# A change to a kernel

A Trainium2 kernel in Tile. Each change is traced through the code before it is run; then its result is given, and at the end why.

## The inputs

From the reference program:

~~~python
D_MODEL = 1024
BATCH = 1
SEQ = 256
DEPTH = 2
GRID_W = 64
CTX_LEN = 256
D_CONV = 512
CONV_K = 31
D_SSD = 512
SSD_HEADDIM = 64
SSD_HEADS = D_SSD // SSD_HEADDIM
SSD_GROUPS = 2
SSD_STATE = 128
SSD_CONV_K = 5
SSD_CHUNK = 128
D_BC = SSD_GROUPS * SSD_STATE
D_XBC = D_SSD + 2 * D_BC
D_MIX = D_CONV + D_SSD
D_IN = 2 * D_CONV + D_SSD + D_XBC + 2 * SSD_HEADS
MOE_GROUPS = 4
MOE_PER_GROUP = 4
N_EXPERTS = MOE_GROUPS * MOE_PER_GROUP
MOE_TOPK = 2
EXPERT_FF = 256
RMS_EPS = 1e-6
LN_EPS = 1e-5
DEPTH_2 = 4
CHUNK = 64
N_MIXERS = 3
EPS = 1e-6
N_FOX = (DEPTH_2 + 2) // 3
N_S5 = (DEPTH_2 + 1) // 3
N_POOL = DEPTH_2 // 3
FOX_HEADS = 16
FOX_HEAD_DIM = D_MODEL // FOX_HEADS
Q_BLOCK = 128
FOX_IN = 3 * D_MODEL + FOX_HEADS
FORGET_BIAS_CENTER = 3.0
S5_GROUP = 16
S5_GROUPS = D_MODEL // S5_GROUP
S5_STATE = 64
S5_DT_MIN = 1e-3
S5_DT_MAX = 1e-1
POOL_WINDOWS = (2, 4, 8, 16)
POOL_GROUPS = len(POOL_WINDOWS)
POOL_WIDTH = D_MODEL // POOL_GROUPS
F32 = jnp.float32
def setup_inputs(seed=0):
    out = dict(first_inputs(seed))
    for name, value in second_inputs(seed + 1).items():
        if name != "x":
            out[name + "_2"] = value
    return out
def setup_inputs(seed=0):
    import zlib
    import numpy as np
    out = dict(_drawn_inputs(seed))
    spreads = {}
    factors = {'g_mix': 3.019,
     'conv_ln_g': 5.606,
     'conv_ln_b': 5.427,
     'ssd_conv_b': 7.797,
     'd_skip': 64.0,
     'ssd_norm_g': 8.363,
     'b_router_group': 39.857,
     'b_router_expert': 27.828,
     's5_a_re_2': 64.0,
     's5_b_re_2': 2.92,
     's5_b_im_2': 2.849,
     's5_c_re_2': 2.9,
     's5_c_im_2': 2.858,
     'pool_b_2': 8.0,
     'g_ffn': 4.906,
     'conv_b': 2.727}
    for name, (base, spread) in spreads.items():
        noise = np.random.default_rng([zlib.crc32(name.encode()), seed]).standard_normal(out[name].shape)
        drawn = base * np.exp(spread * noise) if base else spread * noise
        out[name] = jnp.asarray(drawn.astype(out[name].dtype))
    for name, factor in factors.items():
        out[name] = (out[name] * factor).astype(out[name].dtype)
    return out
~~~

## The kernel

This version passes the check below. Parts that the changes do not touch are left out, as marked.

~~~python
from contextlib import ExitStack
import concourse.bass as bass
import concourse.tile as tile
from concourse import mybir
from concourse._compat import with_exitstack
F32 = mybir.dt.float32
F32R = mybir.dt.float32r
I32 = mybir.dt.int32
BF16 = mybir.dt.bfloat16
AF = mybir.ActivationFunctionType
ALU = mybir.AluOpType
AX = mybir.AxisListType
PSUM = bass.MemoryType.PSUM
P = 128
D = 1024
KC = D // P
T = 256
# ... lines 18 to 22 left out
N_EXP = 16
class Net:
    def __init__(self, ctx, tc, inp, out):
        self.ctx, self.tc, self.nc, self.i, self.out = ctx, tc, tc.nc, inp, out
        self.cp = ctx.enter_context(tc.tile_pool(name="consts", bufs=1))
# ... lines 28 to 30 left out
    def mm(self, out, a, b, start, stop):
        return self.nc.tensor.matmul(out, a, b, start=start, stop=stop, skip_group_check=True)
    def mm3(self, out, wh, wl, xh, xl, start, stop):
        self.mm(out, wh, xh, start, False)
        self.mm(out, wh, xl, False, False)
        self.mm(out, wl, xh, False, stop)
    def split(self, hi, lo, src, lo_eng=None):
        self.nc.scalar.activation(hi, src, AF.Copy)
        (lo_eng or self.nc.vector).tensor_tensor(lo, src, hi.bitcast(F32), op=ALU.subtract)
    def wpool(self, c, raw, w):
        self.wp = c.enter_context(self.tc.tile_pool(name="weights", bufs=1))
        self.wbufs = raw, w
    def raw(self, src, a, n):
        r = self.wp.tile([P, a, n], F32, name="raw", tag="raw", bufs=self.wbufs[0])
        self.nc.sync.dma_start(r, src)
        return r
    def piece(self, src, shape, lo_eng=None, pool=None):
        p, n = pool or (self.wp, self.wbufs[1])
        wh = p.tile([P] + shape, F32R, name="wh", tag="wh", bufs=n)
        wl = p.tile([P] + shape, F32R, name="wl", tag="wl", bufs=n)
        self.split(wh, wl, src, lo_eng)
        return wh, wl
# ... lines 53 to 93 left out
    def rstd(self, r, ps, n, eps=0):
        self.nc.scalar.activation(r, ps, AF.Sqrt, bias=self.eps[:, eps:eps + 1], scale=1.0 / n)
        self.nc.vector.reciprocal(r, r)
    def roots(self, after):
        with self.tc.issue_after(after.ins):
            self.nc.scalar.activation(self.root1, self.eps[:, 0:1], AF.Sqrt)
    def block1(self):
        nc, tc, i = self.nc, self.tc, self.i
        with ExitStack() as c1:
# ... lines 103 to 113 left out
            with tc.tile_pool(name="big", bufs=1) as self.big:
# ... lines 115 to 118 left out
            with tc.tile_pool(name="big1", bufs=1) as big:
# ... lines 120 to 129 left out
            self.b8p = self.ctx.enter_context(tc.tile_pool(name="b8", bufs=1, side="right"))
            self.moe1()
    def mixed(self, l):
        with ExitStack() as c2:
            self.tmp = c2.enter_context(self.tc.tile_pool(name="tmp", bufs=1))
            self.pm = c2.enter_context(self.tc.tile_pool(name="pm", bufs=8, space=PSUM))
# ... lines 136 to 159 left out
        with self.tc.high_priority(offset=-60):
# ... lines 161 to 164 left out
    def params(self, l):
        t = self.c1p.tile([P, VEC], F32, name=f"pv{l}")
        self.nc.sync.dma_start(t, self.i[f"vec{l}"][:, 0:VEC])
        r, at = {}, 0
# ... lines 169 to 175 left out
    def ada(self, l):
        nc, i = self.nc, self.i
        w = i["w_ada"][l].rearrange("(k p) n -> p k n", p=P)
        AD, A, rows = self.AD[l], self.A[l], self.adar
        def turn(b):
            pv = self.PV[l]
            pt = self.pm.tile([P, 4, P], F32, name="adat", tag=self.mmtag)
            for j in range(4):
                nc.tensor.transpose(pt[:, j], rows[:, j], self.ident)
            pt = pt.rearrange("p j (a r) -> p a j r", r=32)
            o = AD[:, 16 * b:16 * b + 16].rearrange("p (a j) s -> p a j s", j=4)
            for a in range(4):
                nc.vector.tensor_tensor(o[:, a], pt[:, a, :, 0:2], pv["b_ada"][:, 16 * b + 4 * a:16 * b + 4 * a + 4, None].to_broadcast([P, 4, 2]), op=ALU.add)
            if b != 1:
                n, at, gn = (0, 8, "g_mix") if b == 0 else (1, 32, "g_ffn")
                nc.vector.scalar_tensor_tensor(A[:, n], AD[:, at:at + 8], 1.0, pv[gn][:, :, None].to_broadcast([P, 8, 2]),
                                               op0=ALU.add, op1=ALU.mult)
# ... lines 193 to 261 left out
    def mixer(self, l):
        nc, i = self.nc, self.i
        last = l == 1
        NS = 1 if last else 2
        NX = T * NS
# ... lines 267 to 288 left out
        bc = lambda t: t[:, None, :].to_broadcast([P, 4, 16])
# ... lines 290 to 295 left out
        nc.vector.tensor_tensor(dta, dt, bc(a), op=ALU.mult)
        l0 = [True] + 17 * [False]
        def proj(r, n):
# ... lines 299 to 303 left out
            wh, wl = self.piece(r, [KC, P])
# ... lines 305 to 326 left out
        rows = self.decays(dta, NS)
# ... lines 328 to 359 left out
        ws, ps = {}, {}
# ... lines 361 to 470 left out
    def conv_norm(self, l, cz, NX):
        nc, pv = self.nc, self.PV[l]
        t = lambda n: self.tmp.tile([P, NX], F32, name=n, tag="t2", bufs=self.t2b)
        pm = self.pm.tile([P, NX], F32, name="mu", tag="mm")
# ... lines 475 to 477 left out
        nc.scalar.activation(mu, pm, AF.Copy, scale=1.0 / 512)
# ... lines 479 to 481 left out
        ps = self.pm.tile([P, NX], F32, name="ssq", tag="mm")
# ... lines 483 to 490 left out
        self.rstd(r, ps, 512, eps=1)
# ... lines 492 to 497 left out
    def decays(self, dta, NS):
        nc, tmp, pm = self.nc, self.tmp, self.pm
# ... lines 500 to 503 left out
        rows = []
        for s in range(NS):
# ... lines 506 to 508 left out
            rows.append(tmp.tile([P, 2, 2, P], F32R, name="rt", tag="rt", bufs=2))
# ... lines 510 to 535 left out
    def ssd(self, l, xbc, xdt, cz, dt, dta, rows, NS, ssq, conv, cnorm):
        nc, pv, tmp, pm = self.nc, self.PV[l], self.tmp, self.pm
# ... lines 538 to 540 left out
        st = self.b16("st", F32)
# ... lines 542 to 545 left out
        def states():
            pw = pm.tile([P, 2, 16], F32, name="pw", tag="mm")
            self.mm(pw[:, 0, 0:8], self.GT, dta[:, 2, 0:8], True, False)
            self.mm(pw[:, 0, 0:8], self.ones, dta[:, 3, 0:8], False, False)
            self.mm(pw[:, 1, 0:8], self.GT, dta[:, 3, 0:8], False, False)
            self.mm(pw[:, 0, 8:16], self.LT, dta[:, 2, 8:16], False, False)
            self.mm(pw[:, 1, 8:16], self.LT, dta[:, 3, 8:16], False, False)
            self.mm(pw[:, 1, 8:16], self.ones, dta[:, 2, 8:16], False, True)
            wst = tmp.tile([P, 2, 16], F32, name="wst")
            nc.scalar.activation(wst, pw, AF.Exp)
            nc.vector.tensor_tensor(wst, wst, dt[:, 2:4], op=ALU.mult)
            yield
            for j in (2, 3):
                pt = pm.tile([P, 512], F32, name="ptx", tag="mm")
                js = slice(j * P, j * P + P)
                for c in range(4):
                    nc.tensor.transpose(pt[:, c * P:c * P + P], xbc[:, c, js], self.ident)
                for d in range(2):
                    nc.vector.tensor_tensor(hd(xw[:, j - 2, d]), hd(pt), wst[:, j - 2, 8 * d:8 * d + 8, None].to_broadcast([P, 8, 64]), op=ALU.mult)
                pb = pm.tile([P, 2, P], F32, name="ptb", tag="mm")
                for g in range(2):
                    nc.tensor.transpose(pb[:, g], xbc[:, 4 + g, js], self.ident)
                nc.scalar.activation(bt[:, j - 2], pb, AF.Copy)
                yield
            for d in range(2):
                ph = pm.tile([P, 512], F32, name="ph", tag="mm")
                for g in range(2):
                    gs = slice(g * T, g * T + T)
                    for j in range(2):
                        self.mm(ph[:, gs], bt[:, j, g], xw[:, j, d, gs], j == 0 and g == 0, j == 1)
                nc.scalar.activation(h0[:, d], ph, AF.Copy)
                yield
        def finish(s, c):
            sl = slice(s * T, s * T + T)
            y = xbc[:, c, sl]
            done = nc.gpsimd.tensor_tensor(y, y, cz[:, 4 + c, sl], op=ALU.mult)
# ... lines 582 to 604 left out
        def head(n, s, c, e):
# ... lines 606 to 627 left out
            py = pm.tile([P, T], F32, name="py", tag="mm")
            for b, (j, d, cols_) in enumerate(((0, 0, slice(0, 2)), (1, 1, slice(2, 4)), (0, 1, 4), (1, 0, 5))):
                for q in range(2):
                    at = slice(b % 2 * P, b % 2 * P + P) if b > 1 else slice(0, T)
# ... lines 632 to 636 left out
        live, n, before = [], 0, states()
        todo = [(s, c, e) for s in reversed(range(NS)) for c in range(4) for e in range(2)]
        half = len(todo) // 2
        sums = []
        while todo or live or later:
            if todo:
                live.insert(0, head(n, *todo.pop(0)))
            live = [g for g in live if next(g, self) is not self]
# ... lines 645 to 664 left out
        for _ in cnorm:
# ... lines 666 to 681 left out
    def moe0(self, cap):
        nc, tc = self.nc, self.tc
        NS, NT, TC = 2, 2 * T, 4
        with ExitStack() as c2:
# ... lines 686 to 693 left out
            def rows(k, pt):
# ... lines 695 to 760 left out
            for e in range(N_EXP + 1):
                if e < N_EXP:
                    gh, gl = ahead
# ... lines 764 to 769 left out
                    _, sidx, wcol, _, _ = self.slot[e // 4]
# ... lines 771 to 798 left out
            for m in added(14):
# ... lines 800 to 802 left out
                done = self.mm(self.ssq, self.ones, sq, m == 0, m == KC - 1)
# ... lines 804 to 836 left out
    def moe1(self):
        nc, tc = self.nc, self.tc
        NT, TC, G, cap = T, 2, 4, 64
        with ExitStack() as c2, ExitStack() as c3:
# ... lines 841 to 847 left out
                def tile(shape, dt, name, tag=None, bufs=1):
                    tag = tag or name
                    if tag == "ph":
                        tag, bufs = "gu", 2
                    return (pa if tag in ("gu", "py") else pb).tile(shape, dt, name=name, tag=tag, bufs=bufs)
# ... lines 853 to 865 left out
            def rows(k, pt):
# ... lines 867 to 901 left out
            acc, ohts = [], []
            def added(p):
                wcol = self.slot[3][2][:, p % 2:p % 2 + 1]
                def part(m):
                    for q in range(2):
                        self.mm(acc[m], y[0][:, q, m * P:m * P + P], ohts[p % 2], p == 6 and q == 0 and m % 2 == 0, p == 7 and q == 1)
# ... lines 908 to 922 left out
            for p in range(N_EXP // 2 + 1):
                if p < N_EXP // 2:
                    g, n = divmod(p, 2)
                    if n == 0 and g < 3:
                        onehot()
                        gts.append(tmp.tile([P, KC, G * cap], F32, name="gt", tag="gt", bufs=2))
                    if p < 6:
                        _, sidx, wcol, _, _ = self.slot[g]
# ... lines 931 to 935 left out
                if p == 7:
                    c3.close()
                    pc = c2.enter_context(tc.tile_pool(name="pacc", bufs=1, space=PSUM))
                    banks = [pc.tile([P, 2, T], F32, name=f"acc{m}") for m in range(KC // 2)]
                    acc = [banks[m // 2][:, m % 2] for m in range(KC)]
# ... lines 941 to 959 left out
    def ahead(self, srcs):
        nc = self.nc
        n, have, two = [0], [], [None]
        def load(src):
# ... lines 964 to 974 left out
            else:
                h = a // 2
                rs = [self.wp.tile([P, h, c], F32, name=t, tag=t, bufs=self.wbufs[1]) for t in ("wh", "wl")]
# ... lines 978 to 987 left out
        for _ in range(12):
# ... lines 989 to 1021 left out
        py = pe.tile([P, 2, 512], F32, name="py", bufs=1)
# ... lines 1023 to 1029 left out
    def tail(self, acc, part, tmp, pe):
        nc, V = self.nc, self.V
# ... lines 1032 to 1049 left out
        nc.scalar.activation(r, self.rs1, AF.Copy, scale=EPS)
# ... lines 1051 to 1058 left out
        self.nc.scalar.activation(h, src, AF.Copy, scale=wcol)
# ... lines 1060 to 1069 left out
    def gathered(self, t, o, cap, pe):
        nc = self.nc
        gh, gl = o[:, 0], o[:, 1]
# ... lines 1073 to 1080 left out
    def expert(self, xh, xl, n, ws, tmp, pe, put, rare=None, early=None, ahead=False):
        nc = self.nc
        def part(w, shape, src):
            if rare is None:
                return self.piece(src, shape)
            r, h, l = (t.rearrange("p (a b) -> p a b", b=shape[-1]) if len(shape) > 1 else t for t in rare)
            nc.sync.dma_start(r, w)
            self.split(h, l, r)
            return h, l
        bank = dict(tag="px", bufs=self.pxb) if rare else {}
        gu = pe.tile([P, 2, 256], F32, name="gu", **(bank or dict(tag="gu", bufs=2)))
        rs, ready = early or [None, None], {}
        half = lambda q, b: part(ws[q][:, 4 * b:4 * b + 4], [4, 256], None if rare else rs[q][:, 4 * b:4 * b + 4])
        for q in range(2):
            if rare is None and rs[q] is None:
                rs[q] = self.raw(ws[q], KC, 256)
            for b in range(2):
                wh, wl = ready.pop((q, b), None) or half(q, b)
# ... lines 1099 to 1119 left out
        py = pe.tile([P, 2, 512], F32, name="py", bufs=1)
        for q in range(2):
            qs = slice(512 * q, 512 * q + 512)
            wh, wl = part(ws[2][:, :, qs], [2, 512], None if rare else rd[:, :, qs])
# ... lines 1124 to 1128 left out
    def spare(self, t, ws):
        rs = [t[:, q] for q in range(2)]
# ... lines 1131 to 1153 left out
    def routed(self, l, NS, f, rows, tmp, pr, nf, xs):
# ... lines 1155 to 1162 left out
        def each(k, xh, xl):
# ... lines 1164 to 1170 left out
        self.mod = self.modulated(l, 1, NS, f, each, xs)
        pl = self.turned(pl, 20, TC, pr, tmp, "ph")
        lg = tmp.tile([P, TC, 20], F32, name="lg")
        nc.vector.tensor_tensor(lg, pl[:, :, 0:20], br[:, None, :].to_broadcast([P, TC, 20]), op=ALU.add)
        nc.vector.tensor_tensor(lg, lg, pl[:, :, 20:40], op=ALU.add)
        return lg
    def route(self, TC, lg, tmp, pr):
# ... lines 1178 to 1181 left out
        b16 = lambda t: t[:, :, :, None].to_broadcast([P, TC, 4, 4])
        tt = lambda o, a, b, op: nc.vector.tensor_tensor(o, a, b, op=op)
# ... lines 1184 to 1186 left out
        rest = t16("p2")
        nc.vector.scalar_tensor_tensor(rest, o1, -1e30, e, op0=ALU.mult, op1=ALU.add)
        _, o2 = self.first_max(rest, "u", tmp, [TC, 4, 4])
        top, sel, kk, comb = t16("s4"), t16("sel"), t16("kk"), t16("comb")
# ... lines 1191 to 1201 left out
        tt(kk, o2, b16(og), ALU.mult)
        todo = [1]
        def weights():
            if not todo:
                return
            todo.pop()
            ge, gs = t4("ge"), tmp.tile([P, TC], F32, name="gs")
            tt(ge, g, gm[:, :, None].to_broadcast([P, TC, 4]), ALU.subtract)
# ... lines 1210 to 1213 left out
            tt(ee, e, b16(m1), ALU.subtract)
# ... lines 1215 to 1222 left out
            tt(es, es, gs[:, :, None].to_broadcast([P, TC, 4]), ALU.mult)
            tt(comb, ee, b16(es), ALU.mult)
        return place, f16(comb), f16(kk), weights
    def slots(self, cap, TC, r, tmp, pr, pairs=False):
        nc = self.nc
        place, comb, kk, weights = r
        FAR = 1 << 20
        G = N_EXP // 4
# ... lines 1231 to 1235 left out
        nc.gpsimd.tensor_copy(c[:, :, :, 1], ip[:, :, None].to_broadcast([P, TC, N_EXP]))
# ... lines 1237 to 1242 left out
        nc.vector.tensor_copy(c[:, :, :, 3], kk)
        self.slot = []
        for g in range(4):
# ... lines 1246 to 1248 left out
            for j in range(TC):
                nc.vector.tensor_tensor(ohr[:, j], place[:, j, gs, None].to_broadcast([P, G, cap]),
                                        slf[:, None, :cap].to_broadcast([P, G, cap]), op=ALU.is_equal)
            if TC == 2:
                nc.scalar.activation(oh, ohr, AF.Copy)
# ... lines 1254 to 1268 left out
            at = None
            if g == 3:
                at = t("at")
                nc.vector.tensor_tensor(at, row, far, op=ALU.add)
            nc.vector.scalar_tensor_tensor(row, row, 2.0, v[:, :, 3], op0=ALU.mult, op1=ALU.add)
            nc.vector.tensor_tensor(sidx, row, far, op=ALU.add)
            self.slot.append((gidx, sidx, wcol, ohr, at))
            if g == 0:
                yield
                weights()
                rest = tmp.tile([P, TC, N_EXP], F32, name="rest", tag="t2", bufs=self.t2b)
                nc.vector.tensor_copy(c[:, :, :, 4], comb)
                nc.vector.tensor_tensor(rest, comb, c[:, :, :, 4], op=ALU.subtract)
                nc.vector.tensor_copy(c[:, :, :, 5], rest)
                nc.vector.tensor_tensor(rest, rest, c[:, :, :, 5], op=ALU.subtract)
                nc.vector.tensor_copy(c[:, :, :, 6], rest)
# ... lines 1285 to 1302 left out
    def homeless(self, cap, TC, r, tmp):
        nc = self.nc
        place, comb, kk, _ = r
# ... lines 1306 to 1311 left out
        nc.vector.tensor_tensor(r, kk, row[:, :, None].to_broadcast([P, TC, N_EXP]), op=ALU.add)
# ... lines 1313 to 1318 left out
    def block2(self):
        nc, tc, i = self.nc, self.tc, self.i
        with ExitStack() as c1:
            self.tmp = c1.enter_context(tc.tile_pool(name="tmp2", bufs=1))
            def banks(n=8):
                self.nbank = n
                return tc.tile_pool(name="pm2", bufs=1, space=PSUM, reuse_waits="tile")
            with banks() as self.pm:
                with tc.high_priority(offset=-400):
                    self.enter2()
                with tc.tile_pool(name="s5p", bufs=1) as self.sp:
                    steps = self.s5_setup()
                    def aside(n=3):
                        with tc.high_priority(offset=-100):
                            for _ in range(n):
                                next(steps, None)
                    self.fox(0, self.V["ffn"][0], aside)
                    aside(1000)
# ... lines 1337 to 1344 stand in the diff
                self.ffn(2, self.V["mix"][3])
                self.fox(1, self.V["ffn"][3])
                self.last()
    def bank(self, shape, dt=F32):
        return self.pm.tile(shape, dt, name="mm", tag="mm", bufs=self.nbank)
    def acc(self):
        b = [self.bank([P, 2, T]) for _ in range(KC // 2)]
        return [b[m // 2][:, m % 2] for m in range(KC)]
    def b8(self, name, dt=F32R):
        return self.b8p.tile([P, KC, T], dt, name=name, tag="b8", bufs=4)
    def setup2(self):
        nc, i = self.nc, self.i
        o = self.cp.tile([P, 106], F32, name="cols")
        nc.sync.dma_start(o, i["vec2"])
        self.V = dict(mix=[o[:, 8 * q:8 * q + 8] for q in range(4)], ffn=[o[:, 32 + 8 * q:40 + 8 * q] for q in range(4)],
                      final=o[:, 64:72], g1=o[:, 72:80], d=o[:, 80:88], pb=o[:, 88:96], ps=o[:, 96:104])
        self.V["gg"] = self.cp.tile([P, KC], F32, name="gg")
        nc.vector.tensor_tensor(self.V["gg"], self.V["g1"], self.V["mix"][0], op=ALU.mult)
        self.bf = o[0:16, 104:106]
    def enter2(self):
        nc = self.nc
        for k in range(KC):
            x = self.x[:, k]
            nc.scalar.activation(x, x, AF.Copy, scale=self.V["g1"][:, k:k + 1])
            nc.gpsimd.tensor_tensor(x, x, self.rs1, op=ALU.mult)
    def rstd2(self, ps):
        r = self.tmp.tile([P, T], F32, name="rstd", tag="rstd", bufs=2)
# ... lines 1372 to 1388 stand in the diff
            nc.gpsimd.tensor_tensor(sq, sq, self.sq, op=ALU.add)
        if k == KC - 1:
            self.sq = self.sq, sq
        else:
            self.sq = sq
    def prep_end(self):
        self.rs = None
    def norm(self):
        if self.rs is None:
            ps = self.bank([P, T])
            for q in range(2):
# ... lines 1400 to 1406 stand in the diff
        n = wd.shape[1]
        gh, gl = self.gh, self.gl
# ... lines 1409 to 1415 stand in the diff
                    self.ffn_down(acc, m, *q)
            for m in range(KC):
                for q in left[-1:] if m < first else left:
                    self.ffn_down(acc, m, *q)
                nc.vector.tensor_tensor(self.x[:, m], self.x[:, m], acc[m], op=ALU.add)
                self.prep(m)
                if each:
                    each(m)
            if not each:
                self.prep_end()
    def ffn_body(self, fp, w, wd, n, acc, gh, gl, lag, aside):
        nc = self.nc
        downs = []
        for c in range(n // 2):
            r = [self.raw(w[:, :, q * n * P + 256 * c:q * n * P + 256 * c + 256], KC, 256) for q in range(2)]
            rd = self.raw(wd[:, 2 * c:2 * c + 2], 2, D)
            for s in range(2):
                f = 2 * c + s
                gu = self.bank([P, 2, T])
                for q in range(2):
                    with self.tc.high_priority(offset=60 if f == 0 and q == 0 else 0):
                        wh, wl = self.piece(r[q][:, :, s * P:s * P + P], [KC, P])
                    for k in range(KC):
                        self.mm3(gu[:, q], wh[:, k], wl[:, k], gh[:, k], gl[:, k], k == 0 and q == 0, k == KC - 1)
                        if k == 3:
                            rs = self.norm()
                t = fp.tile([P, 2, T], F32, name="ft", tag="ft", bufs=2)
                nc.vector.tensor_tensor(t, gu, rs[:, None, :].to_broadcast([P, 2, T]), op=ALU.mult)
# ... lines 1444 to 1446 left out
                ah = fp.tile([P, T], F32R, name="fh", tag="fh", bufs=lag)
                al = fp.tile([P, T], F32R, name="fl", tag="fl", bufs=lag)
                self.split(ah, al, a)
                if downs and f <= n - lag:
                    q = downs.pop(0)
                    for m in range(KC):
                        self.ffn_down(acc, m, *q)
                downs.append((f, n - 1, *self.piece(rd[:, s], [D], pool=(fp, lag)), ah, al))
                if aside:
                    aside()
        if self.layer in (1, 3):
            self.roots(silu)
        return downs
    def ffn_down(self, acc, m, f, last, dh, dl, ah, al):
        ms = slice(m * P, m * P + P)
        self.mm3(acc[m], dh[:, ms], dl[:, ms], ah, al, f == 0 and m % 2 == 0, f == last)
    def linear(self, ws, src_h, src_l, emit, rest, plan=((0, 0, 7), (1, 0, 7), None, (2, 0, 3), None, (2, 3, 7)), pool=None):
        nw = len(ws)
        raws, open_ = [None] * nw, {}
        def part(c, k0, k1):
            m, q = divmod(c, nw)
            if c not in open_:
                if m % 2 == 0:
                    raws[q] = self.raw(ws[q][:, :, m * P:m * P + 256], KC, 256)
                open_[c] = [*self.piece(raws[q][:, :, m % 2 * P:m % 2 * P + P], [KC, P], pool=pool and c == 3 and (pool, 1)), self.bank([P, T])]
            wh, wl, ps = open_[c]
            for k in range(k0, k1):
                self.mm3(ps, wh[:, k], wl[:, k], src_h[:, k], src_l[:, k], k == 0, k == KC - 1)
        rest = iter(rest)
        for p in plan:
            if p is None:
                next(rest, None)
            else:
                part(*p)
        for _ in rest:
            pass
        for m in range(ws[0].shape[2] // P):
            for c in range(nw * m, nw * m + nw):
                part(c, 7 if c < (4 if pool else 3) else 0, KC)
            emit(m, [open_.pop(nw * m + q)[2] for q in range(nw)])
    def fox(self, j, gnext, aside=None):
        with self.tc.tile_pool(name="fox", bufs=1) as fp:
            oh, ol, rest = self.fox_body(j, fp, aside or (lambda: None))
            self.prep_begin(gnext)
            def emit(m, ps):
                self.nc.vector.tensor_tensor(self.x[:, m], self.x[:, m], ps[0], op=ALU.add)
                self.prep(m)
            self.linear([self.i["fox_w_out_2"][j].rearrange("(k p) n -> p k n", p=P)], oh, ol, emit, rest)
            self.prep_end()
    def fox_body(self, j, fp, aside):
        nc, i = self.nc, self.i
        w = i["fox_w_in_2"][j].rearrange("(k p) n -> p k n", p=P)
        gh, gl = self.gh, self.gl
        t = lambda n, shape, bufs=2, dt=F32: fp.tile(shape, dt, name=n, tag="fox_" + n, bufs=bufs)
        wfh, wfl = self.piece(self.raw(i["fox_f"][:, j].rearrange("p (k n) -> p k n", k=KC), KC, 16), [KC, 16])
        pf = self.bank([16, T])
        for k in range(KC):
            self.mm3(pf, wfh[:, k], wfl[:, k], gh[:, k], gl[:, k], k == 0, k == KC - 1)
        rs = self.norm()
        f = t("f", [16, T], 1)
        nc.vector.tensor_tensor(f, pf, rs[0:16], op=ALU.mult)
# ... lines 1508 to 1510 left out
        nc.vector.tensor_tensor_scan(negc, self.ones[0:16, 0:1].to_broadcast([16, T]), f, 0.0, ALU.mult, ALU.add)
        c48 = t("c48", [P, 3, P], 1, F32R)
        nc.vector.memset(c48.bitcast(F32), 0.0)
        for q, at in ((0, 0), (1, 0), (2, P)):
            nc.vector.tensor_copy(c48[0:16, q], negc[:, at:at + P])
            nc.vector.tensor_tensor(c48[32:48, q], negc[:, at:at + P], c48[0:16, q].bitcast(F32), op=ALU.subtract)
        v = t("v", [P, 2, D], 1)
        for b in range(4):
            r = self.raw(w[:, :, 2 * D + 256 * b:2 * D + 256 * b + 256], KC, 256)
            pv = self.bank([P, 2, 256])
            for h in range(2):
                wh, wl = self.piece(r[:, 4 * h:4 * h + 4], [4, 256])
                aside()
                for kk in range(4):
                    k = 4 * h + kk
                    for q in range(2):
                        qs = slice(q * P, q * P + P)
                        self.mm(pv[:, q], gh[:, k, qs], wh[:, kk], k == 0 and q == 0, False)
                        self.mm(pv[:, q], gh[:, k, qs], wl[:, kk], False, False)
                        self.mm(pv[:, q], gl[:, k, qs], wh[:, kk], False, k == KC - 1)
            if b == 0:
                rcol = t("rcol", [P, 2], 1)
                pr = self.bank([P, 2, P])
                for q in range(2):
                    nc.tensor.transpose(pr[:, q], rs[:, q * P:q * P + P], self.ident)
                nc.vector.tensor_copy(rcol, pr[:, :, 0])
            for q in range(2):
                nc.scalar.activation(v[:, q, 256 * b:256 * b + 256], pv[:, q], AF.Copy, scale=rcol[:, q:q + 1])
        oh, ol = self.b8("oh"), self.b8("ol")
        pend = iter(())
        for a in range(4):
            rq = self.raw(w[:, :, 256 * a:256 * a + 256], KC, 256)
            rk = self.raw(w[:, :, D + 256 * a:D + 256 * a + 256], KC, 256)
            for b in range(2):
                qk = t("qk", [P, 2, T])
                for q, (raw, sc) in enumerate(((rq, 0.125), (rk, 1.0))):
                    wh, wl = self.piece(raw[:, :, b * P:b * P + P], [KC, P])
                    aside()
                    ps = self.bank([P, T])
                    for k in range(KC):
                        self.mm3(ps, wh[:, k], wl[:, k], gh[:, k], gl[:, k], k == 0, k == KC - 1)
                    nc.vector.scalar_tensor_tensor(qk[:, q], ps, sc, rs, op0=ALU.mult, op1=ALU.mult)
# ... lines 1553 to 1558 left out
    def heads(self, c, qk, v, c48, oh, ol, t):
        nc = self.nc
        ps = []
        Ls = [self.bank([P, 3, P]) for _ in range(2)]
        for e in range(2):
            h = 2 * c + e
            self.mm(Ls[e], self.pick[:, h:h + 1].to_broadcast([P, P]), c48, True, False)
# ... lines 1566 to 1635 left out
    def pool_layer(self, ffn, g, gnext):
        with self.tc.tile_pool(name="cnt", bufs=1) as ct:
            steps = self.bands(ct)
            xh, xl = (ct.tile([P, 2, D], F32R, name=n) for n in ("pxh", "pxl"))
            def each(m):
# ... lines 1641 to 1647 left out
            with self.tc.tile_pool(name="pool", bufs=1) as fp:
                self.pool_body(g, gnext, fp, xh, xl)
    def pool_body(self, g, gnext, fp, xh, xl):
        nc, i, x = self.nc, self.i, self.x
        t = lambda n, shape, bufs=2, dt=F32: fp.tile(shape, dt, name=n, tag="pl_" + n, bufs=bufs)
        wp = i["pool_w_2"][0]
        ps = self.bank([P, 2])
# ... lines 1655 to 1660 left out
        for j in range(2):
            ts = slice(0, P + 16) if j == 0 else slice(P, T)
            rest = slice(P + 16, T) if j == 0 else slice(0, P)
# ... lines 1664 to 1669 left out
        def window(gi):
# ... lines 1671 to 1680 left out
            raw = self.raw(wp[gi].rearrange("(k p) n -> p k n", p=P), 2, 256)
            return dh, dl, *self.piece(raw, [2, 256])
        ahead = [window(0)]
        for gi in range(4):
            if gi + 1 < 4:
                ahead.append(window(gi + 1))
            dh, dl, wh, wl = ahead.pop(0)
            for q in range(2):
                m = 2 * gi + q
                ps = self.bank([P, T])
                for k in range(2):
                    ms = slice(q * P, q * P + P)
                    self.mm3(ps, wh[:, k, ms], wl[:, k, ms], dh[:, k], dl[:, k], k == 0, k == 1)
                nc.vector.scalar_tensor_tensor(x[:, m], ps, self.V["ps"][:, m:m + 1], x[:, m], op0=ALU.mult, op1=ALU.add)
                self.prep(m)
        self.prep_end()
    def s5_setup(self):
        nc, i = self.nc, self.i
        v = nc.vector
        NS = 32
        sp = self.sp
        arena, at = sp.tile([P, 4096], F32, name="s5a"), [0]
        def take(*shape):
# ... lines 1704 to 1706 left out
            o = arena[:, at[0]:at[0] + n]
            at[0] += n
# ... lines 1709 to 1714 left out
        zi, thl, k1 = tt(), tt(), tt()
        nc.scalar.activation(dt, dt, AF.Exp)
        self.s5r = self.cp.tile([P, NS], F32, name="s5r")
# ... lines 1718 to 1721 left out
        v.tensor_tensor(self.s5r, r, r, op=ALU.mult)
        v.tensor_tensor(zi, ai, dt, op=ALU.mult)
        yield from self.reduce(zi, k1)
# ... lines 1725 to 1727 left out
        v.tensor_tensor(thl, th, thh, op=ALU.subtract)
        it = sp.tile([P, 16], I32, name="it16")
        nc.gpsimd.iota(it, pattern=[[1, 16]], base=0, channel_multiplier=0)
        n16 = sp.tile([P, 16], F32, name="n16")
        v.tensor_copy(n16, it)
        cs = sp.tile([P, 2, 2, NS, 16], F32, name="s5cs")
        ang, lo, kk = big(), big(), big()
        yield
        for q in range(2):
            if q:
                v.tensor_scalar(n16, n16, 16.0, None, op0=ALU.mult)
            nb = n16[:, None, :].to_broadcast([P, NS, 16])
            bc = lambda t: t[:, :, None].to_broadcast([P, NS, 16])
            v.tensor_tensor(ang, bc(thh), nb, op=ALU.mult)
            yield
            yield from self.reduce(ang, kk)
            v.tensor_tensor(lo, bc(thl), nb, op=ALU.mult)
# ... lines 1745 to 1747 left out
            yield from self.cos_sin(cs[:, q, 0], cs[:, q, 1], ang, kk)
        yield
        lr, li, den, t1, fr, fi, gr, gi = (tt() for _ in range(8))
# ... lines 1751 to 1762 left out
        v.tensor_tensor(fi, fi, t1, op=ALU.subtract)
        v.tensor_tensor(fi, fi, den, op=ALU.mult)
        yield
        for o, a, b, op in ((gr, fr, fi, ALU.subtract), (gi, fi, fr, ALU.add)):
# ... lines 1767 to 1771 left out
        for q in range(2):
            b = big()
            nc.sync.dma_start(b, i["s5_v"][:, 96 + 512 * q:608 + 512 * q].rearrange("p (s c) -> p s c", c=16))
            bm.append(b)
# ... lines 1776 to 1778 left out
        fb = lambda t: t[:, :, None].to_broadcast([P, NS, 16])
        pads = [take(KC, P), sp.tile([P, KC, P], F32, name="pad2")]
        ct = sp.tile([P, 2, KC, P], F32, name="s5ct")
        mat = lambda: sp.tile([P, KC, P], F32, name="s5m", tag="s5m", bufs=2)
        def store(t, q):
            self.tc.keep_in_program_order(nc.gpsimd.dma_start(self.bcd.rearrange("m p q n -> q p m n")[q], t))
        def turned(dst, pad, scale):
            for m in range(0, KC, 4):
                ps = self.bank([P, 4, P])
                for b in range(4):
                    nc.tensor.transpose(ps[:, b], pad[:, m + b], self.ident)
                nc.scalar.activation(dst[:, m:m + 4], ps, AF.Copy, scale=scale)
# ... lines 1791 to 1799 left out
        def placed(q):
            p4 = pads[q].rearrange("p m (s e c) -> p (m s) e c", s=4, e=2)
            for e in range(2):
                es = slice(64 * e, 64 * e + 64)
                v.tensor_tensor(p4[es, :, e], ang[es], lo[es], op=ALU.add if q else ALU.subtract)
# ... lines 1805 to 1813 left out
        ps = self.bank([P, KC, 32])
# ... lines 1815 to 1821 left out
        for a in range(4):
            r = slice(32 * a, 32 * a + 32)
            nc.scalar.activation(cb[r, :, r], ps[r], AF.Copy)
# ... lines 1825 to 1836 left out
        lam = lambda t: t[:, :, None].to_broadcast([P, NS, 32])
        for q, op in enumerate((ALU.add, ALU.subtract)):
            b = mat()
            v.tensor_tensor(c4(b), c4(ct[:, q]), lam(lr), op=ALU.mult)
            yield
            u = pads[q]
            v.tensor_tensor(c4(u), c4(ct[:, 1 - q]), lam(li), op=ALU.mult)
            yield
            v.tensor_tensor(b, b, u, op=op)
            store(b, 6 + q)
            yield
    def s5_table(self, sp, su):
        nc = self.nc
# ... lines 1850 to 1858 stand in the diff
        for s in range(NS):
            if s % 8 == 0:
                cs = su.tile([P, 4, 8, 16], F32, name="cs8", tag="cs8", bufs=2)
                for q in range(4):
                    keep(g.dma_start(cs[:, q], csd[:, q, s:s + 8]))
            a = lambda q: cs[:, 2 + q, s % 8, :, None].to_broadcast([P, 16, 8])
            b = lambda q: cs[:, q, s % 8, None, 0:16:2].to_broadcast([P, 16, 8])
            o = lambda q: self.tab[:, s, q].rearrange("p (a b) -> p a b", a=16)
            u = su.tile([P, 16, 8], F32, name="tabu", tag="tabu", bufs=1)
            tt(u, a(1), b(1), op=ALU.mult)
            tt(o(0), a(0), b(0), op=ALU.mult)
            tt(o(0), o(0), u, op=ALU.subtract)
            u = su.tile([P, 16, 8], F32, name="tabu", tag="tabu", bufs=1)
# ... lines 1872 to 1874 left out
    def reduce(self, x, k):
# ... lines 1876 to 1878 left out
        v.tensor_scalar(k, k, magic, None, op0=ALU.subtract)
        yield
        for c in (6.28125, 0.0019340515136718750, 1.2556659146e-06):
            v.scalar_tensor_tensor(x, k, -c, x, op0=ALU.mult, op1=ALU.add)
            yield
    def cos_sin(self, c, s, x, a):
        nc, v = self.nc, self.nc.vector
        pi = 3.141592653589793
        yield from self.reduce(x, a)
        v.tensor_scalar(x, x, 3.1415925, -3.1415925, op0=ALU.min, op1=ALU.max)
        nc.scalar.activation(a, x, AF.Abs)
        yield
        v.tensor_scalar(a, a, -1.0, pi / 2, op0=ALU.mult, op1=ALU.add)
        yield
        nc.scalar.activation(s, x, AF.Sin)
        nc.scalar.activation(c, a, AF.Sin)
# ... lines 1895 to 1906 stand in the diff
            for j in range(2):
                for q in range(2):
                    for a in range(4):
                        self.mm(bu[:, a, q], bc[strip(a), 2 * j + q], u[strip(a), j], j == 0 and q == 0, j == 1)
            bu = bu[:, :, 0:2].rearrange("p a q t -> p q a t")
            tab = self.tab[:, 4 * m:4 * m + 4].rearrange("p a q t -> p q a t")
            A, B, Z = t("A", four), t("B", four), t("Z", four, 1)
            nc.vector.tensor_tensor(A, bu, tab, op=ALU.mult)
# ... lines 1915 to 1924 stand in the diff
            yield
            y = self.bank([P, 2, P])
            for a in range(4):
                self.mm(y[strip(a), 0], bc[:, 8, strip(a)], u[:, 0], True, False)
            for n, (v, q, odd, even) in enumerate(((A, 0, 4, 6), (A, 1, 9, 10), (B, 0, 5, 7), (B, 1, 5, 7))):
                for a in range(4):
# ... lines 1931 to 1975 stand in the diff
        out = []
        def each(m):
            y = self.tmp.tile([P, T], F32, name="finy", tag="rstd", bufs=2)
            nc.scalar.activation(y, self.x[:, m], AF.Copy, scale=self.V["final"][:, m:m + 1])
            if m % 4 == 0:
                out.append([self.bank([P, 4, P]) for _ in range(2)])
            for j in range(2):
                nc.tensor.transpose(out[m // 4][j][:, m % 4], y[:, j * P:j * P + P], self.ident)
        self.ffn(3, None, each=each)
        ps = self.bank([P, 2])
        for j in range(2):
            for q in range(2):
                self.mm(ps[:, j:j + 1], self.sq[q][:, j * P:j * P + P], self.ones[:, 0:1], j == 0 and q == 0, j == 1 and q == 1)
        r = self.tmp.tile([P, 2], F32, name="rcol")
        self.rstd(r, ps, D)
        o = self.b8("fin", F32).rearrange("p k t -> p (k t)").rearrange("p (j h n) -> p j h n", j=2, h=2)
        dst = self.out.rearrange("a (j p) (h n) -> j p (a h) n", p=P, h=2)
        for j in range(2):
            for h in range(2):
                ps = out[h][j].rearrange("p a b -> p (a b)")
                if h:
                    nc.scalar.activation(o[:, j, h], ps, AF.Copy, scale=r[:, j:j + 1])
# ... lines 1998 to 2005 left out
def layout(inputs):
# ... lines 2007 to 2012 left out
    for n in ("x", "ctx"):
        new[n] = a.pop(n)[0].reshape(T, KC, P).transpose(2, 1, 0)
    c = np.concatenate([a.pop("c").ravel(), a.pop("c_ctx")])
    w = {n: a.pop(n) for n in ("b_ada", "g_mix", "g_ffn", "conv_b", "conv_ln_g", "conv_ln_b", "ssd_conv_b", "ssd_norm_g",
                               "conv_w", "ssd_conv_w", "d_skip", "dt_bias", "a_log", "b_router_group", "b_router_expert",
                               "w_router_group", "w_router_expert")}
    for l in range(2):
        v = [col(c)] + [col(w[n][l]) for n in ("b_ada", "g_mix", "g_ffn", "conv_b", "conv_ln_g", "conv_ln_b", "ssd_conv_b",
                                               "ssd_norm_g", "conv_w", "ssd_conv_w")]
        v.append(col(np.repeat(w["d_skip"][l], 64)))
        v += [wide(w[n][l]) for n in ("dt_bias", "a_log", "b_router_group", "b_router_expert")]
        v.append(chunks(a["w_in"][l, :, 2560:2576]))
        v.append(chunks(np.concatenate([w["w_router_group"][l], w["w_router_expert"][l]], axis=1)))
        new[f"vec{l}"] = np.concatenate(v, axis=1)
    new["vec2"] = np.concatenate([col(a.pop(n)) for n in ("mix_norm_g_2", "ffn_norm_g_2", "final_norm_g_2", "g_final", "s5_d_2",
                                                          "pool_b_2", "pool_scale_2")]
                                 + [np.pad(a.pop("fox_b_f_2").T, ((0, P - 16), (0, 0)))], axis=1)
    new["fox_f"] = np.stack([chunks(m[:, 3 * D:]) for m in a["fox_w_in_2"]], axis=1)
    two = lambda v: v.reshape(32, 2, 64, -1).transpose(1, 2, 0, 3).reshape(P, -1)
    new["s5_v"] = np.concatenate([two(a.pop(n)) for n in ("s5_a_re_2", "s5_a_im_2")]
                                 + [two(np.repeat(a.pop("s5_log_dt_2")[0], 64))]
                                 + [two(a.pop(n)) for n in ("s5_b_re_2", "s5_b_im_2")], axis=1)
    cm = np.zeros((4, 2, 16, 2, KC, 2, 64), dtype=a["s5_c_re_2"].dtype)
    for q, n in enumerate(("s5_c_re_2", "s5_c_im_2")):
        v = a.pop(n)[0].reshape(KC, 4, 2, 16, 64)
# ... lines 2038 to 2042 left out
def kernel(**inputs):
# ... lines 2044 to 2050 left out
    out = nc.dram_tensor("out", (1, T, D), F32, kind="ExternalOutput").ap()
# ... lines 2052 to 2055 left out
~~~

## The check

Each version is built for the chip and then run in the instruction-level simulator with its race detector on. The run must end, and the outputs must be finite and agree with the reference within bounds. A version can fail by a data race, a semaphore race, a deadlock, NaN or inf, wrong values, a read of memory that it has not written, or a refusal by the build. The simulator fills memory that was never written with NaN and refuses most reads of bytes that still belong to an earlier tile. Tile gives a tile its slot at its first write; tiles of one tag take their slots in the order in which the code first writes them, while other ready work may be reordered; a deadlock over slots is found when the kernel is built.

## Change 1, to the kernel above

~~~diff
--- before.py
+++ after.py
@@ -1337,8 +1337,8 @@
             with tc.tile_pool(name="s5c", bufs=1) as sp:
                 with banks() as self.pm, tc.tile_pool(name="s5u", bufs=1) as su:
                     self.s5_table(sp, su)
-                    self.ffn(0, self.V["mix"][1])
-                with banks(4) as self.pm, tc.tile_pool(name="s5t", bufs=1) as st:
+                    self.ffn(0, self.V["mix"][1], whole=True)
+                with banks(1) as self.pm, tc.tile_pool(name="s5t", bufs=1) as st:
                     self.s5(st, self.V["ffn"][1])
             with banks() as self.pm:
                 self.pool_layer(lambda each, aside: self.ffn(1, None, each=each, aside=aside), self.V["mix"][2], self.V["ffn"][2])
@@ -1372,17 +1372,18 @@
         self.nc.scalar.activation(r, ps, AF.Sqrt, bias=self.eps[:, 0:1], scale=1.0 / D)
         self.nc.vector.reciprocal(r, r)
         return r
-    def prep_begin(self, g):
+    def prep_begin(self, g, whole=False):
         self.g = g
         if g is not None:
-            self.gh, self.gl = self.b8("gh"), self.b8("gl")
+            self.gh, self.gl = (self.b8("gf", F32), None) if whole else (self.b8("gh"), self.b8("gl"))
     def prep(self, k):
         nc = self.nc
         x = self.x[:, k]
         if self.g is not None:
             s = self.g[:, k:k + 1]
             nc.scalar.activation(self.gh[:, k], x, AF.Copy, scale=s)
-            nc.vector.scalar_tensor_tensor(self.gl[:, k], x, s, self.gh[:, k].bitcast(F32), op0=ALU.mult, op1=ALU.subtract)
+            if self.gl is not None:
+                nc.vector.scalar_tensor_tensor(self.gl[:, k], x, s, self.gh[:, k].bitcast(F32), op0=ALU.mult, op1=ALU.subtract)
         sq = self.tmp.tile([P, T], F32, name="sq", tag="sq", bufs=3)
         nc.scalar.activation(sq, x, AF.Square)
         if 0 < k < KC - 1:
@@ -1400,7 +1401,7 @@
                 self.mm(ps, self.ones, self.sq[q], q == 0, q == 1)
             self.rs = self.rstd2(ps)
         return self.rs
-    def ffn(self, l, gnext, lag=3, each=None, aside=None):
+    def ffn(self, l, gnext, lag=3, each=None, aside=None, whole=False):
         nc, i = self.nc, self.i
         w = i["ffn_w_gate_up_2"][l].rearrange("(k p) n -> p k n", p=P)
         wd = i["ffn_w_down_2"][l].rearrange("(f p) n -> p f n", p=P)
@@ -1409,7 +1410,7 @@
         acc, self.layer = self.acc(), l
         with self.tc.tile_pool(name="ffn", bufs=1) as fp:
             left = self.ffn_body(fp, w, wd, n, acc, gh, gl, lag, aside)
-            self.prep_begin(gnext)
+            self.prep_begin(gnext, whole)
             first = 2 if lag > 2 else 5
             for m in range(first):
                 for q in left[:-1]:
@@ -1850,9 +1851,9 @@
         NS = 32
         csd = self.csd.rearrange("p (a s c) -> p a s c", a=4, s=NS)
         self.tab = sp.tile([P, NS, 2, P], F32, name="s5tab")
-        self.rtab = sp.tile([P, NS, P], F32, name="s5rt")
-        nc.scalar.activation(self.rtab, self.s5r[:, :, None].to_broadcast([P, NS, P]), AF.Copy)
-        nc.gpsimd.memset(self.rtab[:, :, 0:1], 0.0)
+        self.rtab = [sp.tile([P, 4, P], F32, name=f"s5rt{q}") for q in range(2)]
+        for r in self.rtab:
+            nc.gpsimd.memset(r[:, :, 0:1], 0.0)
         keep = self.tc.keep_in_program_order
         g = nc.gpsimd
         tt = lambda *a, **k: keep(g.tensor_tensor(*a, **k))
@@ -1895,12 +1896,16 @@
     def s5(self, st, gnext):
         nc, i = self.nc, self.i
         w = i["s5_w_in_2"][0].rearrange("(k p) n -> p k n", p=P)
+        wg = i["s5_w_glu_2"][0].rearrange("(k p) n -> p k n", p=P)
         t = lambda n, shape, bufs=2, dt=F32: st.tile(shape, dt, name=n, tag="s5_" + n, bufs=bufs)
         yh, yl = self.b8("yh"), self.b8("yl")
-        us, bcs, live = {}, {}, []
+        us, bcs, ys, live = {}, {}, {}, []
         halves = lambda a: a.rearrange("p (k j) -> p j k", j=2)
         strip = lambda a: slice(32 * a, 32 * a + 32)
         four = [P, 2, 4, P]
+        NA = 3
+        accs = lambda: self.pm.tile([P, 2, T], F32, name="acc", tag="acc", bufs=NA)
+        sums, rows = [], {}
         def states(m):
             bc, u = bcs[m], us[m]
             bu = self.pm.tile([P, 4, 4, P], F32, name="bu", tag="bu", bufs=1)
@@ -1915,10 +1920,12 @@
             nc.vector.tensor_tensor(B, bu, tab[:, ::-1], op=ALU.mult)
             nc.gpsimd.tensor_tensor(Z[:, 0], A[:, 0], A[:, 1], op=ALU.add)
             nc.gpsimd.tensor_tensor(Z[:, 1], B[:, 1], B[:, 0], op=ALU.subtract)
+            r = self.rtab[m % 2]
+            nc.scalar.activation(r[:, :, 1:], self.s5r[:, 4 * m:4 * m + 4, None].to_broadcast([P, 4, P - 1]), AF.Copy)
             yield
             for q in range(2):
                 z = Z[:, q].rearrange("p a t -> p (a t)")
-                nc.vector.tensor_tensor_scan(z, self.rtab[:, 4 * m:4 * m + 4].rearrange("p a t -> p (a t)"), z, 0.0, ALU.mult, ALU.add)
+                nc.vector.tensor_tensor_scan(z, r.rearrange("p a t -> p (a t)"), z, 0.0, ALU.mult, ALU.add)
             A, B = t("A", four), t("B", four)
             nc.vector.tensor_tensor(A, Z, tab, op=ALU.mult)
             nc.vector.tensor_tensor(B, Z, tab[:, ::-1], op=ALU.mult)
@@ -1931,45 +1938,86 @@
                     self.mm(y[strip(a), 1], bc[:, odd, strip(a)], v[:, q, a], False, n == 3)
                 for a in range(4):
                     self.mm(y[strip(a), 0, 1:], bc[:, even, strip(a)], v[:, q, a, 0:P - 1], False, n == 3)
-            yy = t("yy", [P, T])
+            yy = ys[m] = t("yy", [P, T])
             nc.vector.scalar_tensor_tensor(halves(yy), u, self.V["d"][:, m:m + 1], y, op0=ALU.mult, op1=ALU.add)
             nc.scalar.activation(yy, yy, AF.Gelu_apprx_tanh)
-            self.split(yh[:, m], yl[:, m], yy)
         def turn(*new):
             live[:] = [g for g in [*live, *new] if next(g, self) is not self]
+        def summed(k):
+            y = ys.pop(k)
+            self.split(yh[:, k], yl[:, k], y)
+            if not sums:
+                sums.extend(accs() for _ in range(NA))
+            for m in range(NA):
+                for q in range(2):
+                    self.mm(sums[m][:, q], rows[k // 2][:, k % 2, q, m * P:m * P + P], y, k == 0 and q == 0, k == KC - 1)
+        def emit(m, ps):
+            g = t("g", [P, T])
+            done = nc.scalar.activation(g, ps[:, 1], AF.Sigmoid)
+            if m == KC - 1:
+                self.roots(done)
+            nc.vector.tensor_tensor(g, ps[:, 0], g, op=ALU.mult)
+            nc.vector.tensor_tensor(self.x[:, m], self.x[:, m], g, op=ALU.add)
+            self.prep(m)
         raw = None
         for m in range(KC):
             if m % 2 == 0:
                 raw = self.raw(w[:, :, P * m:P * m + 256], KC, 256)
-            wh, wl = self.piece(raw[:, :, m % 2 * P:m % 2 * P + P], [KC, P])
+                r = rows[m // 2] = self.wp.tile([P, 2, 2, NA * P], F32, name="raw", tag="raw", bufs=self.wbufs[0])
+                for kk in range(2):
+                    nc.sync.dma_start(r[:, kk], wg[:, m + kk].rearrange("p (q n) -> p q n", q=2)[:, :, 0:NA * P])
             us[m] = t("u", [P, 2, P], 4)
-            bcs[m] = t("bc", [P, 11, P], 3)
+            bcs[m] = t("bc", [P, 11, P], 4)
             nc.sync.dma_start(bcs[m][:, 0:9], self.bcd[m])
             for q in range(2):
                 nc.scalar.activation(bcs[m][:, 9 + q], bcs[m][:, 4 + 2 * q], AF.Copy, scale=-1.0)
+            if m:
+                turn(states(m - 1))
+            if m > 3:
+                summed(m - 4)
             ps = self.bank([P, T])
             for k in range(KC):
-                self.mm3(ps, wh[:, k], wl[:, k], self.gh[:, k], self.gl[:, k], k == 0, k == KC - 1)
+                self.mm(ps, raw[:, k, m % 2 * P:m % 2 * P + P], self.gh[:, k], k == 0, k == KC - 1)
                 if k == 3:
                     rs = self.norm()
             nc.vector.tensor_tensor(us[m], halves(ps), halves(rs), op=ALU.mult)
-            if m:
-                turn(states(m - 1))
-        wg = i["s5_w_glu_2"][0].rearrange("(k p) n -> p k n", p=P)
-        def rest():
-            yield turn(states(KC - 1))
-            while live:
-                yield turn()
-        def emit(m, ps):
-            g = t("g", [P, T])
-            done = nc.scalar.activation(g, ps[1], AF.Sigmoid)
-            if m == KC - 1:
-                self.roots(done)
-            nc.vector.tensor_tensor(g, ps[0], g, op=ALU.mult)
-            nc.vector.tensor_tensor(self.x[:, m], self.x[:, m], g, op=ALU.add)
-            self.prep(m)
+        raws, open_, banks = {}, {}, []
+        def part(c, k0, k1):
+            m, q = divmod(c, 2)
+            if c not in open_:
+                if m % 2 == 0:
+                    at = q * D + (NA + m) * P
+                    n = min(256, D - (NA + m) * P)
+                    raws[q] = self.raw(wg[:, :, at:at + n], KC, n)
+                if c == 0:
+                    b = self.pm.tile([P, 4, 2, T], F32, name="bu", tag="bu", bufs=1)
+                    banks.extend(b[:, a] for a in range(4))
+                if c == 8:
+                    banks.append(accs())
+                open_[c] = self.piece(raws[q][:, :, m % 2 * P:m % 2 * P + P], [KC, P])
+            wh, wl = open_[c]
+            for k in range(k0, k1):
+                self.mm3(banks[m][:, q], wh[:, k], wl[:, k], yh[:, k], yl[:, k], k == 0 and q == 0, k == KC - 1)
         self.prep_begin(gnext)
-        self.linear([wg[:, :, q * D:q * D + D] for q in range(2)], yh, yl, emit, rest(), (None, (0, 0, 5), None, (1, 0, 5), (2, 0, 5), (0, 5, 6), (1, 5, 6), None, (2, 5, 6), (0, 6, 7), (1, 6, 7), (2, 6, 7)))
+        turn(states(KC - 1))
+        summed(4)
+        for c in range(3):
+            part(c, 0, 5)
+        turn()
+        summed(5)
+        for c in range(3):
+            part(c, 5, 6)
+        turn()
+        summed(6)
+        for c in range(3):
+            part(c, 6, 7)
+        summed(7)
+        for m in range(NA):
+            emit(m, sums[m])
+        for c in range(2 * (KC - NA)):
+            part(c, 7 if c < 3 else 0, KC)
+            if c % 2:
+                emit(NA + c // 2, banks[c // 2])
         self.prep_end()
     def last(self):
         nc = self.nc
~~~

### Trace

1. Hunks in order.
- block2: `ffn(0, ..., whole=True)`; the S5 pool opens with `banks(1)` instead of `banks(4)`, so `self.nbank` is 1 for tag `mm`.
- prep_begin/prep: with `whole`, one F32 tile `gf` (tag `b8`), `self.gl` None, no low part.
- ffn: passes `whole` on.
- s5_table: `rtab` becomes two [P,4,P] tiles, column 0 zeroed by GpSimd.
- s5 head: `wg`, `ys`, tag `acc` with NA=3 slots.
- states: fills `r[:, :, 1:]` per m and scans over it.
- s5 body: `yy` kept in `ys`; `summed`; `rows` in tag `raw`; `bc` bufs 4; projection by one fp32 matmul per k; `part` over tags `bu` and `acc`; a new tail.

2. PSUM space. `mm` has one slot of one bank ([P,T] F32 is 1 KiB, padded to 2 KiB). `bu` [P,4,4,P] F32 is 8 KiB, 4 banks. `acc` [P,2,T] F32 is 2 KiB, one bank each, 3 slots. 1+4+3 = 8 banks, which is all that a partition has. Space closes exactly.

3. Does one `mm` slot suffice for the s5 body? Users are `ps` per m, `y` inside `states`, and `ps` inside `norm()`.
- Steady trip, m=5: `turn(states(4))` runs first. The oldest generator takes `y = self.bank([P, 2, P])`, and `scalar_tensor_tensor(halves(yy), u, ..., y, ...)` is its last reader. Only afterwards comes `ps = self.bank([P, T])`. The two never need to be live together.
- First trip, m=0: `ps = self.bank([P, T])`; k=0 writes it and takes the only slot. Matmuls k=1..3 follow. At `if k == 3: rs = self.norm()` the question is whether `self.rs` is already set.

4. State of `self.rs` on entry. `ffn(0, self.V["mix"][1], whole=True)` has `each=None`, so it ends with `if not each: self.prep_end()`, whose body is `self.rs = None`. Then `self.s5(st, self.V["ffn"][1])` starts; between its first line and the m=0 loop no line calls `norm`. Thus `norm()` takes its `self.rs is None` branch: `ps = self.bank([P, T])`, then `self.mm(ps, self.ones, self.sq[q], q == 0, q == 1)`. `bank` asks for tag `mm`, `bufs=self.nbank`, which is 1.

5. Who frees the slot? The projection tile of m=0 is still to be written by k=4..7 and read by `nc.vector.tensor_tensor(us[m], halves(ps), halves(rs), op=ALU.mult)`. That reader needs `rs`, made by `rstd2` from the norm tile. The norm tile's first matmul needs the slot, whose release depends on every accessor of the projection tile, that reader included. The cycle is: norm matmul → slot release → `us[0]` multiply → `rs` → norm matmul. Reordering ready work cannot help, as tiles of one tag are first written in code order, and even the reverse order is excluded. With the former `banks(4)` the norm tile had its own slot. The pool's `reuse_waits="tile"` names how waits are made; it adds no second slot.

6. The whole-precision operand. `gf` is F32, written by `activation(self.gh[:, k], x, ...)`; `self.gl[:, k]` is guarded. In s5 `raw[:, k, ...]` and `self.gh[:, k]` are both F32 in SBUF, with output `ps[P,T]` of 256 columns. The operands agree in dtype and fit one bank. No other ffn or fox reads `self.gl` before `self.prep_begin(gnext)` replaces it with `gh`/`gl`. Tag `b8` (4 slots): at s5 entry `gf`, `yh`, `yl`; the next pair waits at most for `gf`, whose last reader is the m=7 projection, already ahead in order.

7. `rtab`. Column 0 comes from the memset, columns 1..127 from the activation for each m, before the scans of that m after the `yield`. `self.rtab[m % 2]` is rewritten for m+2 at loop trip m+3. The scans of states(m) ran in its second step, trip m+2. Tile orders the write after the read. Every byte read has been written.

8. `ys` timing. `states` has two yields, so it finishes on its third `next`: states(0) is stepped in trips 1, 2, 3, and `summed(0)` runs at m=4, so the key exists. At m=4 `yy[1]` is created before `summed(0)`: two live, bufs 2. `yy[2]` at m=5 takes the slot freed by `summed(0)`. Tail: `turn(states(7))` ends states(5), `summed(4)`; `turn()` ends 6, `summed(5)`; `turn()` ends 7, `summed(6)`, `summed(7)`. `bc` lives over trips m..m+3, four slots. All of these counts hold.

9. Accumulation in `sums[m]`: the only start is k=0, q=0. The Trainium skill's PSUM page says that `first_mm` clears bits over the whole bank, so the q=1 half overwrites on its first matmul and adds later. `banks[m]` in `part` follows the same pattern, with each `b[:, a]` 512 fp32 wide, exactly one bank. The fifth bank, from `accs()` at c=8, reuses a slot of `sums` whose `emit` stands earlier. Widths: for m=4, `n = min(256, 1024 - 896)` = 128, in bounds.

10. Tag `raw`: at m=4 `rows[0]`, `rows[1]`, the new raw and `rows[2]` can be live, four in all. Block 2's `self.wbufs` value is in left-out lines, so this stays undecided; it is not needed for the finding.

11. Ranking. The cycle in step 5 is certain on any schedule, is met at s5's first trip, and is a slot cycle that the build detects. It precedes any run, so values and races never come into play. Forecast: deadlock over the single `mm` slot between the m=0 projection tile and the norm tile.

Verdict before the run: it deadlocks (chance of passing: 3 in 100).

### Result

The version deadlocked.

~~~text
DeadlockException: Deadlock detected!
Tile raw_12850 (needed by I-12851, InstDMACopy from kernel.py::1968) is waiting for a slot of tag 'raw' (without tag= or offset=, a tile's tag is its name) of pool 'weights' (bufs=5); all of that tag's slots are held by raw_12645, raw_12647, raw_12711, raw_12713, raw_12848.
Tile mm_12660 (needed by I-12661, InstMatmult from kernel.py::32) is waiting for a slot of tag 'mm' (without tag= or offset=, a tile's tag is its name) of pool 'pm2' (bufs=1); all of that tag's slots are held by mm_12655.
Tile bc_12854 (needed by I-12855, InstDMACopy from kernel.py::1971) is waiting for a slot of tag 's5_bc' of pool 's5t' (bufs=4); all of that tag's slots are held by bc_12651, bc_12672, bc_12717, bc_12763.
If the tiles on a line above must be live at the same time, raise bufs= for their tag or give some of them another tag.
  line 2100, in kernel: with tile.TileContext(nc) as tc:
~~~

## Trying a fix

Step 5 found this: `mm_12655`, the m=0 projection, holds the only `mm` slot (bufs=1), and `mm_12660` is the tile of `norm()`. The `raw` (bufs=5) and `s5_bc` (bufs=4) lines follow from that stall. The norm tile must end before `ps` is first written.

~~~diff
--- before.py
+++ after.py
@@ -1976,9 +1976,8 @@
             if m > 3:
                 summed(m - 4)
+            rs = self.norm()
             ps = self.bank([P, T])
             for k in range(KC):
                 self.mm(ps, raw[:, k, m % 2 * P:m % 2 * P + P], self.gh[:, k], k == 0, k == KC - 1)
-                if k == 3:
-                    rs = self.norm()
             nc.vector.tensor_tensor(us[m], halves(ps), halves(rs), op=ALU.mult)
         raws, open_, banks = {}, {}, []
~~~

At m=0 the norm tile is written and read by `rstd2` before the projection takes the slot; later calls return `self.rs`. PSUM stays at 1+4+3 banks. With the stall gone, `raw` needs at most four or five slots and `bc` four, which fit. No other place in `s5` holds two `mm` tiles. The remaining risk is a second fault behind the deadlock, in the number of `wh` slots or in the values, which the build never reached. Chance of passing: 85 in 100.

The patched version passed the check.

The run confirms that moving `rs = self.norm()` ahead of `ps` ends the deadlock, and that the `raw` and `s5_bc` waits were its consequences; the patched version was not run on a chip. It cures the fault. It gives up issuing the first four projection matmuls of m=0 before the norm matmuls. "The norm tile must end before `ps` is first written" holds only within tag `mm`: tag `acc` has three slots free until m=4.

## Why change 1 failed

A tag with `bufs=1` cannot hold two tiles live together: the code asks for the slots through `bufs=self.nbank`, and the message shows who holds them. Before the change `banks(4)` protected these lines, since the norm tile found a slot of its own beside the projection tile, so a call of `norm` in the middle of the accumulation was harmless.

On a chip. The build stops while the instructions are being ordered, so no program exists and nothing reaches a chip.

The trace in hindsight. The forecast was right, and step 5 decided it, on the entry state found in step 4; both hold. So do the 8 banks of step 2, the three `next` calls per `states` and `summed(0)` at m=4 in step 8, and the width 128 at m=4 in step 9. Step 10 left the `raw` slot count open; the message prints bufs=5, against the four live tiles counted. The patched version passes the whole check with the rest of the change unaltered, which bears out the counts on space, `rtab`, `ys` and `acc`, and shows that the `raw` slots suffice.

To carry over. When a change cuts the slots of a tag, count the tiles of that tag that must be live together, and look for them also inside each helper called between a tile's first write and its last read, such as a lazily computed norm whose cached value is empty at the first trip. The build deadlocks where the tiles that hold the slots cannot end without the result of the tile that waits for one.
